# A change to a kernel

A Trainium2 kernel in raw Bass. Each change is traced through the code before it is run; then its result is given, and at the end why.

## The inputs

From the reference program:

~~~python
D_MODEL = 1024
BATCH = 1
SEQ = 256
DEPTH = 1
DEC_BATCH = 8
DEC_SEQ = 1
PAST_LEN = 2048
PAGE_SIZE = 128
HEAD_DIM = 64
N_HEADS = 8
ATTN_W = N_HEADS * HEAD_DIM
N_IDX_HEADS = 8
IDX_DIM = 64
TOPK_MAX = 256
N_MEM = 256
N_MEM_HEADS = 4
MEM_W = N_MEM_HEADS * HEAD_DIM
CONV_W = 256
CONV_K = 3
N_BRANCH = 3
N_GROUPS = 4
EXPERTS_PER_GROUP = 8
N_EXPERTS = N_GROUPS * EXPERTS_PER_GROUP
TOP_E = 2
D_EXPERT = 256
ROPE_THETA = 10000.0
ALPHA = (2.0 * DEPTH) ** 0.25
BETA = (8.0 * DEPTH) ** -0.25
QBLOCK = 32
LN_EPS = 1e-5
NEG = -1e30
SPLIT_SIZES = (CONV_W, CONV_W, CONV_W, ATTN_W, ATTN_W, ATTN_W,
               N_IDX_HEADS * IDX_DIM, IDX_DIM, N_IDX_HEADS, MEM_W, N_BRANCH * D_MODEL)
D_IN = sum(SPLIT_SIZES)
kernel_name = "hybrid_conv_dsa_mem_hiermoe_step"
~~~

The reference program's inputs, by name, type and shape:

~~~text
x_prompt: float32 [1, 256, 1024]
x_sample: float32 [8, 1, 1024]
mem_prompt: float32 [1, 256, 1024]
cache_k: float32 [1, 160, 128, 8, 64]
cache_v: float32 [1, 160, 128, 8, 64]
cache_k_idx: float32 [1, 160, 128, 64]
state_conv: float32 [1, 8, 2, 256]
cache_mem_k: float32 [1, 8, 256, 4, 64]
cache_mem_v: float32 [1, 8, 256, 4, 64]
page_table: int32 [8, 16]
w_in: float32 [1, 1024, 6216]
b_gate: float32 [1, 3072]
conv_w: float32 [1, 3, 256]
w_br_conv: float32 [1, 256, 1024]
w_br_attn: float32 [1, 512, 1024]
w_br_mem: float32 [1, 256, 1024]
w_o: float32 [1, 1024, 1024]
w_mem_k: float32 [1, 1024, 256]
w_mem_v: float32 [1, 1024, 256]
ln1_g: float32 [1, 1024]
ln1_b: float32 [1, 1024]
w_group: float32 [1, 1024, 4]
b_group: float32 [1, 4]
w_expert: float32 [1, 1024, 32]
b_expert: float32 [1, 32]
w_up: float32 [1, 32, 1024, 512]
w_down: float32 [1, 32, 256, 1024]
ln2_g: float32 [1, 1024]
ln2_b: float32 [1, 1024]
~~~

## The kernel

This version passes the check below. Parts that the changes do not touch are left out, as marked.

~~~python
from contextlib import ExitStack
import concourse.bass as bass
import numpy as np
from concourse import mybir
F32 = mybir.dt.float32
I32 = mybir.dt.int32
U32 = mybir.dt.uint32
ALU = mybir.AluOpType
ACT = mybir.ActivationFunctionType
AX = mybir.AxisListType
D = 1024
KT = D // 128
SEQ, NS = 256, 8
PAST, PAGE = 2048, 128
NPG = PAST // PAGE
POOL_PAGES = NS * NPG * 5 // 4
H, HD = 8, 64
NMH = 4
AW = H * HD
U0, CB0, CC0, Q0, K0, V0, QI0, KI0, WI0, QM0, G0 = 0, 256, 512, 768, 1280, 1792, 2304, 2816, 2880, 2888, 3144
DIN = G0 + 3 * D
TOPP = SEQ // 4
TOPS = 256
NE, GRP, EPG, DE = 32, 4, 8, 256
CAP = 32
QUADS = NE // 4
ROUNDS = -(-(SEQ + NS) // CAP)
NEG = -1e30
DROPPED = -3e38
ALPHA = 2.0 ** 0.25
EPS = 1e-5
TW = 288
CHUNKS = [(QI0, 512), (KI0, G0 - KI0), (Q0, 512), (K0, 512), (V0, 512), (U0, 512), (CC0, 256)]
MEMC = len(CHUNKS)
NT = 3 * KT
TOK = SEQ + NS
NU_GATE = 2 * (MEMC + 1)
NU_BR = NU_GATE + NT // 2
NU_WO = NU_BR + 4
NU1 = NU_WO + 4
SLOTS1, SLOTS = 4, 12
NWS = 8
UPS, WPQ = 4, 6
WIDE = 4096
PAIRS = QUADS // 2
PC = 8 * CAP
XBANK = (6, 7, 5, 3)
TBANK = (5, 3)
HEAD_TILES = ((12,), (13, 14), (15, 16), (17,), (18,), (19,), (20,), (21,), (22,), (23,), (), ())
TOPK_ROUNDS = ((0, 6), (6, 11), (11, 16))
RING6 = (0, 1, 3, 4, 5, 6)
UNIT = 2048
BITS = 31
# ... lines 54 to 94 left out
def layer(nc, a, o):
# ... lines 96 to 98 left out
    with ctx:
        def sb(name, words, dt=F32):
            return ctx.enter_context(nc.sbuf_tensor(name, [128, words], dt))
        def sem(name):
            return ctx.enter_context(nc.semaphore(name))
# ... lines 104 to 115 left out
        bank = [ctx.enter_context(nc.psum_tensor(f"bank{i}", [128, 512], F32)) for i in range(8)]
        def c(name):
            at, w = where[name]
            return cst[:, at:at + w]
# ... lines 120 to 128 left out
        def gate_bank(n):
            return 5 if n % 2 == 0 else 4 if n < 4 else 6
        def slot(n):
            return ring[:, n * UNIT:(n + 1) * UNIT]
# ... lines 133 to 165 left out
        def mi(words):
            at = used[0]
            used[0] += words
            assert used[0] <= 2600, used[0]
            return misc[:, at:at + words]
# ... lines 171 to 185 left out
        def sp_(n):
            at = spare[0]
            spare[0] += n
            assert spare[0] <= 6912
            return gate_t[:, at:at + n]
# ... lines 191 to 203 left out
        def cols(col):
            return lambda t: proj[0:(128 if t < 2 else NS), t, col:col + 128]
        T_JOBS = [((lambda k: lambda t: memtok[:, t, 128 * k:128 * k + 128])(k), False, [(memT[:, k, :], 0, 256)])
# ... lines 207 to 213 left out
        NTA = len(T_JOBS)
        T_JOBS += [((lambda i: lambda t: tmp[:, t, 128 * i:128 * i + 128])(i), False, [(mkT[:, i, :], 0, 256)])
                   for i in range(2)]
        NTJ = len(T_JOBS)
        SA_VALUES, SA_ALL = 9, 10
        OUT_V = 16 * 6
# ... lines 220 to 231 left out
        SG = work[:, 6400:7168].rearrange("p (t n) -> p t n", t=3)
        th, hm = work[:, 7168:7424], work[:, 7424:7680]
        GT = [work[:, 264 * i:264 * i + 264] for i in range(2)]
# ... lines 235 to 237 left out
        def wide(i):
            return ring[:, i * WIDE:(i + 1) * WIDE]
# ... lines 240 to 242 left out
        mem_in, small_in, cmk_in, cmv_in = sem("mem_in"), sem("small_in"), sem("cmk_in"), sem("cmv_in")
        knew_in, kg_in, vg_in, xres_in, ln_in = (sem(n) for n in ("knew_in", "kg_in", "vg_in", "xres_in", "ln_in"))
        ln2_in = sem("ln2_in")
        unit_in = [sem(f"unit_in{i}") for i in range(SLOTS1 + 4)]
# ... lines 247 to 257 left out
        bias_ready = sem("bias_ready")
        at_s, at_m, at_e, at_p, at_t, at_pt, at_v, at_oe = (sem(n) for n in (
            "at_s", "at_m", "at_e", "at_p", "at_t", "at_pt", "at_v", "at_oe"))
        sa_d, sa_p, sa_a = sem("sa_d"), sem("sa_p"), sem("sa_a")
        br_ps, br_done, att_ready = sem("br_ps"), sem("br_done"), sem("att_ready")
# ... lines 263 to 282 left out
        def unit_slot(n):
            return n % SLOTS1 if n < NU_WO else 8 + n - NU_WO
        def unit_sem(n):
            return unit_in[n % SLOTS1 if n < NU_WO else SLOTS1 + n - NU_WO]
# ... lines 287 to 310 left out
        UC = []
# ... lines 312 to 330 left out
            def expert_unit(w, u, e0):
                d = wslot[w].rearrange("p (j n) -> p j n", j=4)
                if u < UPS:
                    s = w_up[bass.ds(e0, 4), :, :].rearrange("j (p r) n -> p j (r n)", p=128)
                    at = 1024 * u
                else:
                    s = w_dn[bass.ds(e0, 4), :, :].rearrange("j (p r) n -> p j (r n)", p=128)
                    at = 1024 * (u - UPS)
                sp.dma_start(d, s[:, :, at:at + 1024]).then_inc(quad_in[w], 16)
# ... lines 340 to 361 left out
        def _(pe):
            mm = nc.tensor.matmul
            def tr(out, in_, n=128):
                return nc.tensor.transpose(out, in_, ident[0:n, 0:n])
# ... lines 366 to 382 left out
            def search_step():
                pe.wait_ge(cnt_sb, step[0] + 1)
                mm(bank[6][:, 0:1], c("block"), small[:, 0:1], start=True, stop=True).then_inc(cnt_ps, 1)
                step[0] += 1
# ... lines 387 to 412 left out
            def query_turn():
                pe.wait_ge(proj_free, 2)
                for h in range(H):
                    tr(bank[7][:, 8 * h:8 * h + 8], qi_twice[0:NS, 128 * h:128 * h + 128], NS)
                for t in range(2):
                    tr(bank[7][:, 256 + 128 * t:384 + 128 * t], ki2[:, t, :])
                mm(bank[6][:, 0:8], c("rep16")[0:NS, :], proj[0:NS, 2, WI0:WI0 + 8], start=True, stop=True)\
                    .then_inc(rep_ps, 1)
            def key_turn(g):
                if g == 0:
                    pe.wait_ge(rep_sb, 1)
                    pe.wait_ge(kidx_in, 16)
                else:
                    pe.wait_ge(kt_sb, g)
                for i in range(4):
                    last = tr(bank[7][:, 128 * i:128 * i + 128],
                              kidx[:, 8 * g + 2 * i:8 * g + 2 * i + 2, :].rearrange("p j d -> p (j d)"))
                last.then_inc(kt_ps, 1)
            def key_scores(g):
                pe.wait_ge(kt_sb, g + 1)
                if g:
                    pe.wait_ge(ks_sb, g)
                for i in range(4):
                    last = mm(bank[6][:, 128 * i:128 * i + 128], kt4[g % 2][:, 128 * i:128 * i + 128], QB,
                              start=True, stop=True)
                last.then_inc(ks_ps, 1)
            def first_keys(k):
                if k == 2:
                    query_turn()
                if k >= 4:
                    if k > 4:
                        key_scores(k - 5)
                    key_turn(k - 4)
            def more_keys(g0):
                def then(k):
                    if k >= 2:
                        if k > 2:
                            key_scores(g0 + k - 3)
                        key_turn(g0 + k - 2)
                return then
# ... lines 453 to 460 left out
            def new_key(k):
                if k == 1:
                    pe.wait_ge(rep_sb, 2)
                    mm(bank[7][:, 0:1], c("rep16")[0:NS, :], small[0:NS, 8:9], start=True, stop=True)
                    mm(bank[7][:, 256:512], c("rep16")[0:NS, :], proj[0:NS, 2, QM0:QM0 + 256], start=True, stop=True)\
                        .then_inc(rep_ps, 1)
                if k >= 2:
                    search_step()
            def odd_steps(k):
                if k % 2 == 1:
                    search_step()
# ... lines 472 to 500 left out
            def sample_max(s, heads):
                pe.wait_ge(sa_d, 6 * s + 1)
                tr(bank[7][0:heads, 0:128], mxs[:, 0:heads]).then_inc(sa_p, 1)
            def sample_spread(s, heads):
                pe.wait_ge(sa_d, 6 * s + 2)
                mm(bank[7][:, 128:128 + heads], mxw[0:heads, :], ident[0:heads, 0:heads], start=True, stop=True)\
                    .then_inc(sa_p, 1)
            def sample_sum(s, heads):
                pe.wait_ge(sa_d, 6 * s + 4)
                mm(bank[7][:, 136:136 + heads], c("block"), esum[:, 0:heads], start=True, stop=True).then_inc(sa_p, 1)
            def sample_values(s, heads, n_i, probs, vals):
                pe.wait_ge(sa_d, 6 * s + 5)
                for i in range(n_i):
                    for j in range(heads // 2):
                        last = mm(bank[7][32 * j:32 * j + 32, 384:512], probs(i)[:, 16 * j:16 * j + 32],
                                  vals(i)[:, 128 * j:128 * j + 128], start=(i == 0), stop=(i == n_i - 1))
                last.then_inc(sa_p, 1)
            def sample_turn(s, heads):
                pe.wait_ge(sa_d, 6 * s + 6)
                m = 16 * heads
                tr(bank[7][:, 0:m], vsb[0:m, :], m).then_inc(sa_p, 1)
            def mem_sample(k):
                search_step()
                if k == 1:
                    sample_max(0, NMH)
                if k == 3:
                    sample_spread(0, NMH)
                if k == 5:
                    sample_sum(0, NMH)
                if k == 7:
                    pe.wait_ge(cmv_in, 16)
                    sample_values(0, NMH, 16, lambda i: PB_mem[:, 32 * i:32 * i + 48], lambda i: cmem[1][:, i, :])
# ... lines 533 to 573 left out
            def index_scores(h):
                p0, b = 64 * (h % 2), bank[h % 2]
                if h >= 2:
                    pe.wait_ge(is_act, h - 1)
                for t in range(2):
                    last = mm(b[:, 256 * t:256 * t + 256], qiT[p0:p0 + 64, h // 2, 128 * t:128 * t + 128],
                              kiT[p0:p0 + 64, :], start=True, stop=True)
                last.then_inc(is_ps, 1)
# ... lines 582 to 614 left out
            def turn(n):
                pe.wait_ge(at_p, n + 1)
                if n >= 2:
                    pe.wait_ge(at_pt, n - 1)
                for t in range(2):
                    for kt in range(2):
                        last = tr(bank[2 + n % 2][:, 256 * kt + 128 * t:256 * kt + 128 * t + 128],
                                  P1[n % 3][:, 256 * t + 128 * kt:256 * t + 128 * kt + 128])
                last.then_inc(at_t, 1)
            def values(n):
                mem = n < NMH
                h = n if mem else n - NMH
                pe.wait_ge(at_pt, n + 1)
                p0 = 64 * (h % 2)
                if n >= 2 and n % 2 == 0:
                    pe.wait_ge(at_oe, n // 2)
                for kt in range(2):
                    v_ = mv_tok[:, kt, HD * h:HD * h + HD] if mem else proj[:, kt, V0 + HD * h:V0 + HD * h + HD]
                    last = mm(bank[4][p0:p0 + 64, 0:256], v_, P2[n % 2][:, 256 * kt:256 * kt + 256],
                              start=(kt == 0), stop=(kt == 1))
                last.then_inc(at_v, 1)
# ... lines 636 to 685 left out
            def wo(k):
                u = NU_WO + k // 2
                if k % 2 == 0:
                    pe.wait_ge(unit_sem(u), UC[u])
                return slot(unit_slot(u)).rearrange("p (k n) -> p k n", k=2)[:, k % 2, :]
            def wo_first(k):
                w = wo(k)
                pe.wait_ge(m_ready, k + 1)
                for dh in range(2):
                    last = mm(bank[dh][:, :], mT[k][:, 0:128], w[:, 512 * dh:512 * dh + 512],
                              start=(k == 0), stop=(k == KT - 1))
                return last
# ... lines 698 to 715 left out
            def h_turn(t):
                for k in range(KT):
                    last = tr(bank[5 + k // 4][:, 128 * (k % 4):128 * (k % 4) + 128], h3[:, t, 128 * k:128 * k + 128])
                    if k % 4 == 3:
                        last.then_inc(ht_ps, 1)
            def logits(t):
                m = 128 if t < 2 else NS
                for k in range(KT):
                    last = mm(bank[0][0:m, 36 * t:36 * t + 36], hT[:, k, 128 * t:128 * t + m], wr[:, k, :],
                              start=(k == 0), stop=(k == KT - 1))
                return last
# ... lines 727 to 784 left out
            def gate_turn(q):
                pe.wait_ge(pair_g, q // 2 + 1)
                for t in range(3):
                    m = 128 if t < 2 else NS
                    last = tr(bank[7][:, 128 * t:128 * t + m],
                              SG[0:m, t, 4 * CAP * (q % 2):4 * CAP * (q % 2) + 4 * CAP], m)
                last.then_inc(gt_ps, 1)
            def mid_turn(q):
                pe.wait_ge(up_h, q + 1)
                for f in range(2):
                    last = tr(bank[5][:, 128 * f:128 * f + 128], hmid[:, f::2])
                last.then_inc(ht2_ps, 1)
# ... lines 797 to 891 left out
        def _(act):
# ... lines 893 to 901 left out
            act.dma_start(brow[0:24, :], a["b_gate"][0].rearrange("(c p) -> c p", p=128)).then_inc(small_in, 16)
            with nc.allow_non_contiguous_dma(reason="six columns"):
                for cc in range(2):
                    act.dma_start(convw[:, 3 * cc:3 * cc + 3],
                                  a["conv_w"][0][:, 128 * cc:128 * cc + 128].rearrange("j p -> p j"))\
                        .then_inc(small_in, 16)
            act.dma_start(memtok, a["mem_prompt"][0].rearrange("(t p) n -> p t n", p=128)).then_inc(mem_in, 16)
            for g in range(16):
                act.wait_ge(kt_ps, g + 1)
                if g >= 2:
                    act.wait_ge(ks_ps, g - 1)
                act.activation(kt4[g % 2], bank[7][:, :], ACT.Copy).then_inc(kt_sb, 1)
            for i in range(2):
                act.dma_start(cmem[i].rearrange("p i n -> p (i n)"),
                              a[("cache_mem_k", "cache_mem_v")[i]][0].rearrange("b (l i) h d -> (b l) (i h d)", i=16))\
                    .then_inc((cmk_in, cmv_in)[i], 16)
            act.wait_ge(st_ps, 1)
            act.activation(stT, bank[7][:, 256:288], ACT.Copy)
            act.activation(bg, bank[7][:, 288:312], ACT.Copy, scale=0.5).then_inc(st_sb, 1)
            def turned(n):
                act.wait_ge(tr_ps, n + 1)
                b = bank[TBANK[n % 2]] if n < NTA else bank[2 + n % 2]
                for dst, lo, hi in T_JOBS[n][2]:
                    last = act.activation(dst, b[:, lo:hi], ACT.Copy)
                last.then_inc(tr_sb, 1)
            for n in range(NTA):
                if n == KT:
                    act.wait_ge(o_v, OUT_V)
                turned(n)
            def sample_exp(s, heads, n_i):
                act.wait_ge(sa_d, 6 * s + 3)
                act.activation(ssc[:, 0:n_i * heads], ssc[:, 0:n_i * heads], ACT.Exp).then_inc(sa_a, 1)
            sample_exp(0, NMH, 16)
            act.wait_ge(st_sb, 1)
            def gate_out(n):
                act.wait_ge(gate_ps, n + 1)
                if n == 18:
                    act.wait_ge(idx_ready, 1)
                act.activation(gate[n], bank[gate_bank(n)][:, 0:TOK], ACT.Tanh, bias=bg[:, n:n + 1], scale=0.5)\
                    .then_inc(act_gate, 1)
            gate_out(0)
            gate_out(1)
            turned(NTA)
            turned(NTA + 1)
            for n in range(2, 8):
                gate_out(n)
            def index_relu(h):
                act.wait_ge(is_ps, h + 1)
                if h == 0:
                    act.wait_ge(o_mem, 32)
                if h >= 2:
                    act.wait_ge(is_dve, h - 1)
                act.activation(tmp[:, h % 2, :], bank[h % 2][:, :], ACT.Relu, scale=0.125).then_inc(is_act, 1)
            index_relu(0)
            index_relu(1)
            gate_out(8)
            gate_out(9)
            for h in (2, 3, 4, 5):
                index_relu(h)
            gate_out(10)
            for h in (6, 7):
                index_relu(h)
            act.wait_ge(o_conv, 48)
            def exps(n):
                act.wait_ge(at_m, n + 1)
                st = 8 * (n % 3)
                for t in range(2):
                    s = P1[n % 3][:, 256 * t:256 * t + 256]
                    act.activation(s, s, ACT.Exp, bias=stats[:, st + t:st + t + 1],
                                   accum_out=stats[:, st + 2 + t:st + 3 + t]).then_inc(at_e, 1)
            exps(0)
            exps(1)
            for n in range(NMH + H):
                act.wait_ge(at_t, n + 1)
                if n >= 2:
                    act.wait_ge(at_v, n - 1)
                act.activation(P2[n % 2], bank[2 + n % 2][:, :], ACT.Copy).then_inc(at_pt, 1)
                if n == 0:
                    gate_out(11)
                for g in HEAD_TILES[n]:
                    gate_out(g)
                if n + 2 < NMH + H:
                    exps(n + 2)
            sample_exp(1, H, 17)
            act.wait_ge(sa_p, SA_VALUES)
            act.dma_start(xres[:, 0:2, :], a["x_prompt"][0].rearrange("(t p) n -> p t n", p=128)).then_inc(xres_in, 16)
            act.dma_start(xres[0:NS, 2, :], a["x_sample"].rearrange("b t n -> (b t) n")).then_inc(xres_in, 16)
            act.dma_start(lng, a["ln1_g"].broadcast_to([128, D])).then_inc(ln_in, 16)
            act.dma_start(lnb, a["ln1_b"].broadcast_to([128, D])).then_inc(ln_in, 16)
            act.dma_start(wr[:, :, 0:4], a["w_group"][0].rearrange("(k p) n -> p k n", p=128)).then_inc(ln_in, 16)
            act.dma_start(wr[:, :, 4:36], a["w_expert"][0].rearrange("(k p) n -> p k n", p=128)).then_inc(ln_in, 16)
            act.dma_start(rb[:, 0:4], a["b_group"].broadcast_to([128, 4])).then_inc(ln_in, 16)
            act.dma_start(rb[:, 4:36], a["b_expert"].broadcast_to([128, 32])).then_inc(ln_in, 16)
            act.wait_ge(xres_in, 32)
            act.activation(xres[:, 0:2, :], xres[:, 0:2, :], ACT.Copy, scale=ALPHA).then_inc(xr_ready, 1)
            act.activation(xres[0:NS, 2, :], xres[0:NS, 2, :], ACT.Copy, scale=ALPHA).then_inc(xr_ready, 1)
            def std(i, t):
                act.wait_ge(var_ready, i)
                m = 128 if t < 2 else NS
                act.activation(stats[0:m, 40 + t:41 + t], stats[0:m, 36 + t:37 + t], ACT.Sqrt).then_inc(std_ready, 1)
            def h_turned(i, t):
                for half in range(2):
                    act.wait_ge(ht_ps, i + half)
                    act.activation(hT[:, 4 * half:4 * half + 4, 128 * t:128 * t + 128],
                                   bank[5 + half][:, :].rearrange("p (k n) -> p k n", k=4), ACT.Copy).then_inc(ht_sb, 1)
            std(1, 0)
            std(2, 2)
            h_turned(1, 0)
            act.wait_ge(ht_ps, 3)
            act.activation(hT[:, :, 256:264], bank[7][:, 0:64].rearrange("p (k n) -> p k n", k=KT),
                           ACT.Copy).then_inc(ht_sb, 1)
            std(3, 1)
            h_turned(4, 1)
            act.wait_ge(mask_ready, 1)
            e_ = rt[:, 96:108].rearrange("p (t n) -> p t n", t=3)
            act.activation(e_, e_, ACT.Exp)
            e2 = rt[:, 108:111]
            act.activation(e2, e2, ACT.Exp).then_inc(exp_ready, 1)
            act.wait_ge(wo_ps, 3)
            act.dma_start(ln2g, a["ln2_g"].broadcast_to([128, D])).then_inc(ln2_in, 16)
            act.dma_start(ln2b, a["ln2_b"].broadcast_to([128, D])).then_inc(ln2_in, 16)
            act.wait_ge(route_ready, 1)
            def gathered(pair, half):
                for i in range(2):
                    act.wait_ge(gat_ps, 4 * pair + 2 * half + i + 1)
                    k = 4 * half + 2 * i
                    act.activation(xTe[pair % 2][:, k:k + 2, :].rearrange("p k n -> p (k n)"), bank[6 + i][:, :],
                                   ACT.Copy).then_inc(gat_sb, 1)
            gathered(0, 0)
            gathered(0, 1)
            for q in range(QUADS):
                act.wait_ge(used_w, WPQ * q + UPS)
                act.activation(th, bank[5][:, 0:256], ACT.Tanh, scale=0.5).then_inc(up_th, 1)
                act.wait_ge(gt_ps, q + 1)
                act.activation(GT[q % 2], bank[7][:, 0:264], ACT.Copy).then_inc(gt_sb, 1)
                if q + 2 < QUADS:
                    gathered(q // 2 + 1, q % 2)
                act.wait_ge(ht2_ps, q + 1)
                act.activation(hT2.rearrange("p f n -> p (f n)"), bank[5][:, 0:256], ACT.Copy).then_inc(ht2_sb, 1)
                act.wait_ge(used_w, WPQ * (q + 1))
                act.activation(Ysb[:, 0:512], bank[6][:, :], ACT.Copy).then_inc(y_act, 1)
            def more(it):
                act.wait_ge(more_gx, it + 1)
                for i in range(2):
                    act.activation(xTe[0][:, 4 * i:4 * i + 4, 0:128], bank[i][:, :].rearrange("p (k n) -> p k n", k=4),
                                   ACT.Copy)
                act.activation(GT[0], bank[4][:, 0:264], ACT.Copy).then_inc(more_xe, 1)
                act.wait_ge(used_w, WPQ * QUADS + WPQ * it + UPS)
                act.activation(th, bank[2][:, 0:256], ACT.Tanh, scale=0.5).then_inc(more_th, 1)
                act.wait_ge(more_ht, it + 1)
                act.activation(hT2.rearrange("p f n -> p (f n)"), bank[3][:, 0:256], ACT.Copy).then_inc(more_hts, 1)
                act.wait_ge(used_w, WPQ * QUADS + WPQ * it + WPQ)
                act.activation(Ysb[:, 0:512], bank[5][:, :], ACT.Copy)
                act.activation(Ysb[:, 512:1024], bank[6][:, :], ACT.Copy).then_inc(more_y, 1)
            most = act.value_load(cnt_u[0:1, 0:1], min_val=0, max_val=SEQ + NS)
            with act.If(most > CAP):
                with act.Fori(0, ROUNDS - 1) as r:
                    with act.Fori(0, QUADS) as q:
                        more(QUADS * r + q)
            for t in range(3):
                act.wait_ge(var_ready, 4 + t)
                m = 128 if t < 2 else NS
                act.activation(stats[0:m, 40 + t:41 + t], stats[0:m, 36 + t:37 + t], ACT.Sqrt).then_inc(std_ready, 1)
        @block.gpsimd
        def _(pool):
            pool.dma_start(page_sb[:, :], a["page_table"].rearrange("b (g o) -> (b g) o", o=1)).then_inc(page_in, 16)
            pool.wait_ge(page_in, 16)
            pool.wait_ge(unit_sem(1), UC[1])
            pool.indirect_dma_start(kidx.rearrange("p j d -> p (j d)"), None,
                                    a["cache_k_idx"][0].rearrange("g j d -> g (j d)"),
                                    bass.IndirectOffsetOnAxis(ap=page_sb[:, 0:1], axis=0)).then_inc(kidx_in, 16)
            def tiles(dst):
                return dst.rearrange("(t p) n -> p t n", p=128)
            pool.wait_ge(proj_free, 2)
            pool.dma_start(tiles(o["kidx_prompt"]), proj[:, 0:2, KI0:KI0 + HD]).then_inc(o_v, 16)
            pool.dma_start(o["kidx_sample"], proj[0:NS, 2, KI0:KI0 + HD]).then_inc(o_v, 16)
            pool.wait_ge(proj_free, 4)
            pool.dma_start(tiles(o["k_prompt"]), proj[:, 0:2, K0:K0 + AW]).then_inc(o_v, 16)
            pool.dma_start(o["k_sample"], proj[0:NS, 2, K0:K0 + AW]).then_inc(o_v, 16)
            pool.wait_ge(proj_free, 5)
            pool.dma_start(tiles(o["v_prompt"]), proj[:, 0:2, V0:V0 + AW]).then_inc(o_v, 16)
            pool.dma_start(o["v_sample"], proj[0:NS, 2, V0:V0 + AW]).then_inc(o_v, 16)
            pool.wait_ge(proj_free, 7)
            pool.dma_start(o["conv_prompt"], proj[126:128, 1, U0:U0 + 256]).then_inc(o_conv, 16)
            pool.dma_start(o["conv_sample"][:, 1, :], proj[0:NS, 2, U0:U0 + 256]).then_inc(o_conv, 16)
            pool.dma_start(o["conv_sample"][:, 0, :], a["state_conv"][0][:, 1, :]).then_inc(o_conv, 16)
            pool.wait_ge(tr_ps, NTA)
            pool.wait_ge(qr_ps, 1)
            pool.memset(knew, 0.0).then_inc(new_zero, 1)
            pool.memset(vnew, 0.0).then_inc(new_zero, 1)
            pool.wait_ge(new_zero, 2)
            pool.dma_start(knew[0:128:16, :], proj[0:NS, 2, K0:K0 + AW]).then_inc(knew_in, 16)
            pool.dma_start(vnew[0:128:16, :], proj[0:NS, 2, V0:V0 + AW]).then_inc(knew_in, 16)
            pool.wait_ge(proj_free, MEMC + 1)
            pool.dma_start(tiles(o["memk_prompt"]), mk_tok).then_inc(o_mem, 16)
            pool.dma_start(tiles(o["memv_prompt"]), mv_tok).then_inc(o_mem, 16)
            pool.wait_ge(idx_ready, 1)
            ck = a["cache_k"][0].rearrange("g j h d -> (g j) (h d)")
            cv = a["cache_v"][0].rearrange("g j h d -> (g j) (h d)")
            for i in range(16):
                pool.indirect_dma_start(Kg[:, i, :], None, ck,
                                        bass.IndirectOffsetOnAxis(ap=idx_sb[:, i:i + 1], axis=0)).then_inc(kg_in, 16)
            pool.wait_ge(sa_p, 4)
            for i in range(16):
                pool.indirect_dma_start(Vg[:, i, :], None, cv,
                                        bass.IndirectOffsetOnAxis(ap=idx_sb[:, i:i + 1], axis=0)).then_inc(vg_in, 16)
            pool.wait_ge(m_ready, KT)
            pool.memset(h3[:, 2, :], 0.0).then_inc(pad_h, 1)
            pool.wait_ge(y_ready, 1)
            pool.dma_start(o["y_prompt"][0:128, :], y3[:, 0, :]).then_inc(out_done, 16)
            pool.wait_ge(y_ready, 2)
            pool.dma_start(o["y_prompt"][128:256, :], y3[:, 1, :]).then_inc(out_done, 16)
            pool.wait_ge(y_ready, 3)
            pool.dma_start(o["y_sample"], y3[0:NS, 2, :]).then_inc(out_done, 16)
            pool.wait_ge(o_v, 16 * 6)
            pool.wait_ge(o_conv, 48)
            pool.wait_ge(o_mem, 32)
            pool.wait_ge(out_done, 48)
        @block.vector
        def _(dve):
            V = nc.vector
            counts = {}
            def link(ins, s=dchain):
                counts[s.name] = counts.get(s.name, 0) + 1
                ins.then_inc(s, 1)
                dve.wait_ge(s, counts[s.name])
            def tt(out, x, y, op, s=dchain):
                link(V.tensor_tensor(out, x, y, op), s)
            def ts(out, x, s1, s2=None, op0=ALU.mult, op1=None, s=dchain):
                if op1 is None:
                    link(V.tensor_scalar(out, x, s1, None, op0), s)
                else:
                    link(V.tensor_scalar(out, x, s1, s2, op0, op1), s)
            link(V.memset(xT[:, :, 264:288], 0.0), zero_pad)
            V.memset(PB_mem[:, 512:528], 0.0)
            link(V.memset(PB_new, 0.0))
            for i, p in enumerate((0, 2)):
                dve.wait_ge(xt_ps, p + 1)
                link(V.tensor_copy(xT[:, 2 * p:2 * p + 2, 0:256],
                                   bank[XBANK[p]][:, :].rearrange("p (k n) -> p k n", k=2)), xt_sb)
            dve.wait_ge(xt_ps, 5)
            link(V.tensor_copy(xT[:, :, 256:264], bank[2][:, 0:64].rearrange("p (k n) -> p k n", k=KT)), xt_sb)
            dve.wait_ge(cst_in, 16)
            cos = c("cos").rearrange("p (t n) -> p t n", t=3)
            sin = c("sin").rearrange("p (t n) -> p t n", t=3)
            def heads_of(ap):
                return ap.rearrange("p (h d) -> p h d", d=HD)
            def rope(out, x, m, t, w, buf):
                n = w // HD
                x_, o_, b_ = heads_of(x), heads_of(out), heads_of(buf)
                cb = cos[0:m, t, :].unsqueeze(1).broadcast_to([m, n, HD])
                s_lo = sin[0:m, t, 0:32].unsqueeze(1).broadcast_to([m, n, 32])
                s_hi = sin[0:m, t, 32:64].unsqueeze(1).broadcast_to([m, n, 32])
                V.tensor_tensor(b_[:, :, 0:32], x_[:, :, 32:64], s_lo, ALU.mult)
                link(V.tensor_tensor(b_[:, :, 32:64], x_[:, :, 0:32], s_hi, ALU.mult))
                tt(o_, x_, cb, ALU.mult)
                tt(o_, o_, b_, ALU.add)
            def samples_in(i):
                col, w = CHUNKS[i]
                for j in range(4):
                    ins = V.tensor_copy(proj[0:NS, 2, col + j * w // 4:col + (j + 1) * w // 4],
                                        bank[4 + i % 2][32 * j:32 * j + NS, 0:w // 4])
                return ins
            def evacuate(i):
                dve.wait_ge(unit_used, 2 * i + 2)
                bk = [bank[2 * (i % 2 if i < MEMC else 0) + t] for t in range(2)]
                if i == MEMC:
                    for t in range(2):
                        V.tensor_copy(mv_tok[:, t, :], bk[t][:, 256:512])
                        ins = V.tensor_copy(mk_tok[:, t, :], bk[t][:, 0:256])
                    link(ins, proj_free)
                    return
                col, w = CHUNKS[i]
                link(samples_in(i))
                if col in (QI0, Q0, K0):
                    for t in range(2):
                        rope(proj[:, t, col:col + w], bk[t][:, 0:w], 128, t, w, tmp[:, t, :])
                    rope(tmp[0:NS, 0, :], proj[0:NS, 2, col:col + w], NS, 2, w, tmp[0:NS, 1, :])
                    link(V.tensor_copy(proj[0:NS, 2, col:col + w], tmp[0:NS, 0, :]), proj_free)
                elif col == KI0:
                    for t in range(2):
                        V.tensor_copy(proj[:, t, WI0:WI0 + 264], bk[t][:, 64:328])
                        rope(proj[:, t, KI0:KI0 + HD], bk[t][:, 0:HD], 128, t, HD, tmp[:, t, 0:HD])
                        for d in range(2):
                            link(V.tensor_copy(ki2[:, t, HD * d:HD * d + HD], proj[:, t, KI0:KI0 + HD]))
                    rope(tmp[0:NS, 0, 0:HD], proj[0:NS, 2, KI0:KI0 + HD], NS, 2, HD, tmp[0:NS, 1, 0:HD])
                    link(V.tensor_copy(proj[0:NS, 2, KI0:KI0 + HD], tmp[0:NS, 0, 0:HD]), proj_free)
                elif col == CC0:
                    for t in range(2):
                        tt(proj[:, t, U0:U0 + 256], bk[t][:, 0:256], proj[:, t, U0:U0 + 256], ALU.mult)
                    tt(proj[0:NS, 2, U0:U0 + 256], proj[0:NS, 2, CC0:CC0 + 256], proj[0:NS, 2, U0:U0 + 256],
                       ALU.mult, proj_free)
                else:
                    V.tensor_copy(proj[:, 0, col:col + w], bk[0][:, 0:w])
                    link(V.tensor_copy(proj[:, 1, col:col + w], bk[1][:, 0:w]), proj_free)
            evacuate(0)
            twice = qi_twice[0:NS, :].rearrange("p (h r d) -> p h r d", h=H, r=2)
            for r in range(2):
                link(V.tensor_copy(twice[:, :, r, :], heads_of(proj[0:NS, 2, QI0:QI0 + 512])))
            evacuate(1)
            delta = c("delta")
            dve.wait_ge(rep_ps, 1)
            link(V.tensor_copy(kiT, bank[7][:, 256:512]))
            ts(small[:, 16:24], bank[6][:, 0:8], float(8 ** -0.5))
            ts(small[:, 16:24], small[:, 16:24], 0.125)
            tt(Wsel.rearrange("p (h b) -> p h b", h=H), small[:, 16:24].unsqueeze(2).broadcast_to([128, H, NS]),
               delta.unsqueeze(1).broadcast_to([128, H, NS]), ALU.mult)
            link(V.memset(QB, 0.0))
            link(V.tensor_copy(QB[0:64, 0:64], bank[7][0:64, 0:64]))
            link(V.tensor_copy(QB[64:128, 64:128], bank[7][64:128, 0:64]), rep_sb)
            def key_weights(g):
                dve.wait_ge(ks_ps, g + 1)
                w8 = Wsel.unsqueeze(1).broadcast_to([128, 8, 64])
                link(V.scalar_tensor_tensor(weighted, bank[6][:, :].rearrange("p (j n) -> p j n", j=8), 0.0, w8,
                                            ALU.max, ALU.mult), ks_sb)
                link(V.tensor_reduce(score[:, 8 * g:8 * g + 8], weighted, AX.X, ALU.add))
            for g in range(4):
                key_weights(g)
            evacuate(2)
            for g in range(4, 10):
                key_weights(g)
            evacuate(3)
            for g in range(10, 16):
                key_weights(g)
            q_s = heads_of(proj[0:NS, 2, QI0:QI0 + 512])
            tt(heads_of(kt4[0][0:NS, :]), q_s, proj[0:NS, 2, KI0:KI0 + HD].unsqueeze(1).broadcast_to([NS, H, HD]), ALU.mult)
            link(V.tensor_reduce(small[0:NS, 24:32], heads_of(kt4[0][0:NS, :]), AX.X, ALU.add))
            ts(small[0:NS, 24:32], small[0:NS, 24:32], 0.0, 0.125, ALU.max, ALU.mult)
            ts(small[0:NS, 32:40], proj[0:NS, 2, WI0:WI0 + 8], float(8 ** -0.5))
            tt(small[0:NS, 24:32], small[0:NS, 24:32], small[0:NS, 32:40], ALU.mult)
            link(V.tensor_reduce(small[0:NS, 8:9], small[0:NS, 24:32], AX.X, ALU.add), rep_sb)
            evacuate(4)
            dve.wait_ge(rep_ps, 2)
            snew = small[:, 1:2]
            link(V.tensor_copy(snew, bank[7][:, 0:1]))
            link(V.tensor_copy(qmrep, bank[7][:, 256:512]))
            last_pg = c("last")
            count, need, sgn, mag, cand, tb = (small[:, i:i + 1] for i in (0, 2, 3, 4, 5, 6))
            tt(small[:, 7:8], snew, last_pg, ALU.mult)
            ts(small[:, 9:10], last_pg, 1.0, None, ALU.subtract)
            tt(small[:, 10:11], small[:, 7:8], small[:, 9:10], ALU.add)
            link(V.tensor_copy(score[:, 128:129], small[:, 10:11]))
            def count_ge(src, thr):
                link(V.tensor_scalar(gt, src, thr, 0.0, ALU.is_ge, ALU.add, accum_out=count), cnt_sb)
            other = PAST + 1 - TOPS + 1
            asked = [0]
            def ask():
                if asked[0] == 0:
                    count_ge(score, 0.0)
                else:
                    ts(cand.bitcast(U32), mag.bitcast(U32), 1 << (BITS - asked[0]), None, ALU.bitwise_or)
                    count_ge(sgnd, cand)
                asked[0] += 1
            def take():
                dve.wait_ge(cnt_ps, asked[0])
                total = bank[6][:, 0:1]
                if asked[0] > 1:
                    ts(tb.bitcast(U32), total, need, float(1 << (BITS + 1 - asked[0])), ALU.is_ge, ALU.mult)
                    tt(mag.bitcast(U32), mag.bitcast(U32), tb.bitcast(U32), ALU.bitwise_or)
                    return
                ts(small[:, 11:12], total, float(TOPS), None, ALU.is_ge)
                ts(sgn, small[:, 11:12], 2.0, -1.0, ALU.mult, ALU.add)
                ts(need, small[:, 11:12], float(TOPS - other), float(other), ALU.mult, ALU.add)
                ts(sgnd[:, 0:128], score[:, 0:128], sgn)
                tt(small[:, 7:8], small[:, 7:8], sgn, ALU.mult)
                tt(sgnd[:, 128:129], small[:, 7:8], small[:, 9:10], ALU.add)
                link(V.memset(mag, 0.0))
            def key_dot(i, heads, qr, key, pr, s=dchain):
                tt(pr[:, 0:heads * HD], key, qr, ALU.mult)
                link(V.tensor_reduce(ssc[:, heads * i:heads * i + heads], heads_of(pr[:, 0:heads * HD]), AX.X, ALU.add), s)
            def mem_dot(i):
                key_dot(i, NMH, qmrep, cmem[0][:, i, :], mprod[i % 2])
            def sample_max(heads, n_i, bias):
                s_ = ssc[:, 0:n_i * heads]
                if bias is None:
                    ts(s_, s_, 0.125)
                else:
                    link(V.scalar_tensor_tensor(s_.rearrange("p (i h) -> p i h", h=heads),
                                                s_.rearrange("p (i h) -> p i h", h=heads), 0.125,
                                                bias.unsqueeze(2).broadcast_to([128, n_i, heads]), ALU.mult, ALU.add))
                link(V.tensor_reduce(mxs[:, 0:heads], s_.rearrange("p (i h) -> p h i", h=heads), AX.X, ALU.max), sa_d)
            def sample_spread(s, heads):
                dve.wait_ge(sa_p, 5 * s + 1)
                link(V.tensor_reduce(mxb[0:heads, :], bank[7][0:heads, 0:128].rearrange("p (b l) -> p b l", l=16),
                                     AX.X, ALU.max))
                link(V.tensor_copy(mxw[0:heads, :].rearrange("p (b l) -> p b l", l=16),
                                   mxb[0:heads, :].unsqueeze(2).broadcast_to([heads, NS, 16])), sa_d)
            def sample_shift(s, heads, n_i):
                dve.wait_ge(sa_p, 5 * s + 2)
                s3 = ssc[:, 0:n_i * heads].rearrange("p (i h) -> p i h", h=heads)
                tt(s3, s3, bank[7][:, 128:128 + heads].unsqueeze(1).broadcast_to([128, n_i, heads]), ALU.subtract, sa_d)
            def sample_sum(s, heads, n_i):
                dve.wait_ge(sa_a, s + 1)
                link(V.tensor_reduce(esum[:, 0:heads], ssc[:, 0:n_i * heads].rearrange("p (i h) -> p h i", h=heads),
                                     AX.X, ALU.add), sa_d)
            def sample_probs(s, heads, n_i, parts):
                dve.wait_ge(sa_p, 5 * s + 3)
                link(V.reciprocal(rsum[:, 0:heads], bank[7][:, 136:136 + heads]))
                s3 = ssc[:, 0:n_i * heads].rearrange("p (i h) -> p i h", h=heads)
                tt(s3, s3, rsum[:, 0:heads].unsqueeze(1).broadcast_to([128, n_i, heads]), ALU.mult)
                for dst, i0, i1 in parts:
                    n = (i1 - i0) * heads
                    tt(dst[:, 0:8 * n].rearrange("p (s b) -> p s b", b=8),
                       ssc[:, i0 * heads:i1 * heads].unsqueeze(2).broadcast_to([128, n, 8]),
                       delta.unsqueeze(1).broadcast_to([128, n, 8]), ALU.mult, sa_d if i1 == n_i else dchain)
            def sample_out(s, heads):
                dve.wait_ge(sa_p, 5 * s + 4)
                m = 16 * heads
                link(V.tensor_copy(vsb[0:m, :], bank[7][0:m, 384:512]), sa_d)
            def sample_place(s, heads, dst, end):
                dve.wait_ge(sa_p, 5 * s + 5)
                o_ = bank[7][:, 0:16 * heads].rearrange("p (c n) -> p c n", n=32)
                link(V.tensor_copy(dst[0:64, :, 256:264], o_[0:64, :, 0:8]))
                link(V.tensor_copy(dst[64:128, :, 256:264], o_[64:128, :, 8:16]), end)
            def conv_start(cc):
                z, y = zc[:, cc, 0:258], convT[:, cc, 0:256]
                ts(y, z[:, 0:256], convw[:, 3 * cc:3 * cc + 1])
            def conv_tap(cc, j):
                z, y = zc[:, cc, 0:258], convT[:, cc, 0:256]
                link(V.scalar_tensor_tensor(y, z[:, j:j + 256], convw[:, 3 * cc + j:3 * cc + j + 1], y, ALU.mult, ALU.add))
            def conv_gate(cc):
                y = convT[:, cc, 0:256]
                tt(y, y, cbT[:, cc, 0:256], ALU.mult)
            def conv_samples(cc):
                w = [convw[:, 3 * cc + j:3 * cc + j + 1] for j in range(3)]
                zs, ys = zc[:, cc, 258:266], convT[:, cc, 256:264]
                ts(ys, stT[:, 8 * cc:8 * cc + 8], w[0])
                link(V.scalar_tensor_tensor(ys, stT[:, 16 + 8 * cc:24 + 8 * cc], w[1], ys, ALU.mult, ALU.add))
                link(V.scalar_tensor_tensor(ys, zs, w[2], ys, ALU.mult, ALU.add))
                tt(ys, ys, cbT[:, cc, 256:264], ALU.mult)
# ... lines 1332 to 1422 left out
            def paired(x):
                return x.rearrange("p (c g r) -> p c r g", c=4, r=2)
            def straight(x):
                return x.rearrange("p (c r g) -> p c r g", c=4, r=2)
# ... lines 1427 to 1452 left out
            def topk_round(i):
                t, r = i // (TOPP // 8), i % (TOPP // 8)
                link(V.max(stats[:, 24:32], mbias[:, t, :]))
                link(V.match_replace(mbias[:, t, :], stats[:, 24:32], mbias[:, t, :], DROPPED))
                if r == TOPP // 8 - 1:
                    ts(mbias[:, t, :], mbias[:, t, :], DROPPED / 1.5, NEG, ALU.is_gt, ALU.mult)
                    tt(mbias[:, t, :], mbias[:, t, :], causal[:, t, :], ALU.add)
            def softmax(n):
                dve.wait_ge(at_s, n + 1)
                s = P1[n % 3]
                if n >= 3:
                    dve.wait_ge(at_t, n - 2)
                st = stats[:, 8 * (n % 3):8 * (n % 3) + 8]
                if n < NMH:
                    ts(s, bank[n % 2][:, :], 0.125)
                else:
                    link(V.scalar_tensor_tensor(s, bank[n % 2][:, :], 0.125, mbias.rearrange("p t n -> p (t n)"),
                                                ALU.mult, ALU.add))
                link(V.tensor_reduce(st[:, 0:2], s.rearrange("p (t n) -> p t n", t=2), AX.X, ALU.max, negate=True), at_m)
            def normalise(n):
                dve.wait_ge(at_e, 2 * n + 2)
                st = stats[:, 8 * (n % 3):8 * (n % 3) + 8]
                link(V.reciprocal(st[:, 4:6], st[:, 2:4]))
                s = P1[n % 3]
                for t in range(2):
                    link(V.tensor_scalar(s[:, 256 * t:256 * t + 256], s[:, 256 * t:256 * t + 256], st[:, 4 + t:5 + t],
                                         None, ALU.mult), at_p if t else dchain)
            def head_out(n):
                dve.wait_ge(at_v, n + 2)
                dst = memoT[:, n // 2, 0:256] if n < NMH else attnT[:, (n - NMH) // 2, 0:256]
                link(V.tensor_copy(dst, bank[4][:, 0:256]), at_oe)
            def merge(j):
                br, n = j // KT, j % KT
                dve.wait_ge(br_ps, j + 1)
                g_ = (gate[n], mT[n], gate[KT + n])[br]
                link(V.scalar_tensor_tensor(g_, g_, 1.0, bank[5 + j % 2][:, 0:TOK], ALU.add, ALU.mult), br_done)
                if br:
                    tt(mT[n], mT[n], gate[(br - 1) * KT + n], ALU.add, m_ready if br == 2 else dchain)
# ... lines 1491 to 1493 left out
            for n in range(NMH + H):
# ... lines 1495 to 1500 left out
                if n == 3:
                    dve.wait_ge(kg_in, 16 * 16)
                    dve.wait_ge(knew_in, 32)
                if n == 10:
# ... lines 1505 to 1537 left out
            def ln_stats(x3, t, base):
                m = 128 if t < 2 else NS
                st = stats[0:m, 0:12]
                for i in range(2):
                    link(V.bn_stats(st[:, 6 * i:6 * i + 6], x3[0:m, t, 512 * i:512 * i + 512]))
                link(V.bn_aggr(stats[0:m, 44 + 2 * t:46 + 2 * t], st))
                ts(stats[0:m, 36 + t:37 + t], stats[0:m, 45 + 2 * t:46 + 2 * t], EPS, None, ALU.add, s=var_ready)
            def ln_finish(x3, t, turn_, lng, lnb, done_sem):
                m = 128 if t < 2 else NS
                x_ = x3[0:m, t, :]
                link(V.scalar_tensor_tensor(x_, x_, stats[0:m, 44 + 2 * t:45 + 2 * t], lng[0:m, :],
                                            ALU.subtract, ALU.mult))
                dve.wait_ge(std_ready, turn_)
                link(V.reciprocal(stats[0:m, 40 + t:41 + t], stats[0:m, 40 + t:41 + t]))
                link(V.scalar_tensor_tensor(x_, x_, stats[0:m, 40 + t:41 + t], lnb[0:m, :], ALU.mult, ALU.add), done_sem)
            def residual(t):
                for dh in range(2):
                    cs = slice(512 * dh, 512 * dh + 512)
                    link(V.scalar_tensor_tensor(h3[:, t, cs], bank[2 * t + dh][:, :], 0.5, xres[:, t, cs],
                                                ALU.mult, ALU.add))
# ... lines 1558 to 1592 left out
            def b3(x, n):
                return x.unsqueeze(2).broadcast_to([128, 3, n])
            def one_hot(out, x, mx, n, rank, t_):
                link(V.tensor_reduce(mx, x, AX.X, ALU.max))
                tt(t_, x, b3(mx, n), ALU.is_equal)
                tt(t_, t_, c(rank).unsqueeze(1).broadcast_to([128, 3, n]), ALU.mult)
                link(V.tensor_reduce(w3, t_, AX.X, ALU.max))
                tt(out, t_, b3(w3, n), ALU.is_equal)
# ... lines 1601 to 1638 left out
            def slots_of(pair):
                pos8 = posm[:, :, 8 * pair:8 * pair + 8]
                for t in range(3):
                    link(V.tensor_tensor(s8[:, t], pos8[:, t].unsqueeze(2).broadcast_to([128, 8, CAP]), io8,
                                         ALU.is_equal), pair_s if t == 2 else dchain)
            def gates_of(pair):
                gat8 = gatew[:, :, 8 * pair:8 * pair + 8]
                for t in range(3):
                    link(V.tensor_tensor(g8[:, t], gat8[:, t].unsqueeze(2).broadcast_to([128, 8, CAP]), s8[:, t],
                                         ALU.mult), pair_g if t == 2 else dchain)
# ... lines 1649 to 1719 left out
def kernel(**inputs):
# ... lines 1721 to 1726 left out
    for n, v in arrays.items():
        feed[f"in_{n}"] = v
        a[n] = nc.dram_tensor(f"in_{n}", v.shape, mybir.dt.from_np(v.dtype), kind="ExternalInput").ap()
# ... lines 1730 to 1735 left out
    for n, s, _ in shapes:
        o[n] = nc.dram_tensor(f"out_{n}", s, F32, kind="ExternalOutput").ap()
# ... lines 1738 to 1741 left out
~~~

## The check

Each version is built for the chip and then run in the instruction-level simulator with its race detector on. The run must end, and the outputs must be finite and agree with the reference within bounds. A version can fail by a data race, a semaphore race, a deadlock, NaN or inf, wrong values, a read of memory that it has not written, or a refusal by the build. The simulator fills memory that was never written with NaN and refuses most reads of bytes that still belong to an earlier tile.

## Change 1, to the kernel above

~~~diff
--- before.py
+++ after.py
@@ -1099,10 +1099,14 @@
             ck = a["cache_k"][0].rearrange("g j h d -> (g j) (h d)")
             cv = a["cache_v"][0].rearrange("g j h d -> (g j) (h d)")
             for i in range(16):
+                if i >= 2:
+                    pool.wait_ge(kg_in, 16 * (i - 1))
                 pool.indirect_dma_start(Kg[:, i, :], None, ck,
                                         bass.IndirectOffsetOnAxis(ap=idx_sb[:, i:i + 1], axis=0)).then_inc(kg_in, 16)
             pool.wait_ge(sa_p, 4)
             for i in range(16):
+                if i % 2 == 0:
+                    pool.wait_ge(at_t, 3 + i // 2)
                 pool.indirect_dma_start(Vg[:, i, :], None, cv,
                                         bass.IndirectOffsetOnAxis(ap=idx_sb[:, i:i + 1], axis=0)).then_inc(vg_in, 16)
             pool.wait_ge(m_ready, KT)
~~~

### Trace

1. The diff, by hunk.
   - Kg loop: for `i >= 2` the Pool queue gains `pool.wait_ge(kg_in, 16 * (i - 1))` before each indirect gather into `Kg[:, i, :]`. It touches semaphore `kg_in`, with values 16 to 224.
   - Vg loop: for even `i` the Pool queue gains `pool.wait_ge(at_t, 3 + i // 2)`. It touches semaphore `at_t`, with values 3 to 10.
   - No buffer, bank, shape or operand changes.

2. Values of the first wait. Trips `i=0` and `i=1` issue with no wait. At `i=2` the wait is 16, at `i=3` 32, at `i=8` 112, and at `i=15` 224. Each gather carries `.then_inc(kg_in, 16)`, so at trip `i` exactly `i` gathers are issued, worth 16·i. The wait asks for 16·(i−1), one gather less than the total, so the count can always be reached. Nothing in this loop can hang.

3. Which increments meet that wait? At `i=2`, gathers 0 and 1 can both be in flight: nothing stands between their issues. Both increment `kg_in`, and the wait is for 16. Gather 0 finishing gives 16, gather 1 finishing alone gives 16, and a mix of engine completions, for example 9 from gather 0 and 7 from gather 1, also gives 16. The Trainium skill's page on DMA says that the 16 engines finish independently and that two DMAs in flight sharing one semaphore let the later one's early completions fill the earlier one's count.

4. Is there another order between gathers 0 and 1? Both are issued from the Pool queue, but that page also says that being on the same queue does not order the writes of two DMAs, and that nothing orders DMAs across the engines. Their issue order therefore does not say whose increments arrive first. The `i=2` wait has no unique set of increments behind it.

5. A middle trip: at `i=8` the wait is 112 with gathers 0 to 7 issued, worth 128. The wait before gather 7 was for 96 with seven issued. That wait leaves 16 units outstanding, which may belong to any of the gathers still unfinished, and gather 7 adds 16 more. The same ambiguity holds, and it holds at `i=15` with 240 issued and 224 awaited.

6. Does any data depend on the early wait? Gather `i` writes `Kg[:, i, :]`, a slice of its own, and reads `idx_sb[:, i:i + 1]`, guarded by `idx_ready`. The vector queue reads only after `dve.wait_ge(kg_in, 16 * 16)`, the full 256. No byte is read early because of step 3, so values and NaN are not at stake; the fault lies in the semaphore itself.

7. How do the printed DMA waits of the kernel before the change compare? `o_v` is awaited at 96 of 96, `o_conv` at 48 of 48, `o_mem` at 32 of 32, `knew_in` at 32 of 32, `xres_in` at 32 of 32, and `kg_in` at 256 of 256. Ring loads use a semaphore per slot through `unit_sem`, and the quads use `quad_in[w]`. A partial count with a second DMA in flight is new among these lines.

8. The second hunk: can `at_t` reach 10? `turn(n)` ends in `last.then_inc(at_t, 1)`, and the head loops run over `NMH + H` = 12 turns, so the count can reach 12. All increments come from the tensor queue, whose matmuls complete in program order, so 3, 4, …, 10 each name one turn, 2 to 9.

9. Could the second hunk close a cycle? The last pair, `i=14` and `i=15`, wait for turn 9. Turn 9 needs `at_p` 10, from `normalise(9)`, which needs exps and scores of head 9. A cycle would need one of those to stand behind `vg_in`. The only printed use of `vg_in` is its increment; its waits are in left-out lines, as are the body of the `n == 10` branch and the PE call of sample 1's values. At `n == 10` on the vector queue a wait would come late in the head loop, but whether `normalise(9)` precedes it is not printed. Scalar's `sample_exp(1, H, 17)` and `SA_VALUES` wait come after all 12 heads, so they show no cycle.

10. Could the Kg throttle delay its consumer for ever? The vector wait at `n == 3` for 256 needs all 16 gathers, and past Pool's earlier waits, which the change does not touch, these wait only on each other's increments and on `idx_ready`. The Kg waits precede the `at_t` waits in Pool order, so no circle forms there.

11. Weighing. The new `kg_in` waits at `i=2` to 14 units later are met by interchangeable increments of unordered DMAs on every schedule, and come first in Pool order. The `at_t` waits show no fault in the printed lines. What remains open is whether the detector treats gathers on one Pool queue as ordered. The forecast is a semaphore race reported on `kg_in`, first at the wait for 16.

Verdict before the run: it fails with a semaphore race (chance of passing: 20 in 100).

### Result

The version failed with a semaphore race.

~~~text
SemaphoreRace: Pool (I-3296) waits for semaphore $112 kg_in >= 16, which can be met by Pool (I-3290) (incremented it to 16) and also by Pool (I-3293) (incremented it to 32): on hardware the wait may pass after either.
~~~

## Trying a fix

Step 3 found this fault: $112 `kg_in` >= 16 at `i=2` is met by I-3290 or by I-3293, gathers 0 and 1. A repair must await every increment issued so far, while still holding two gathers in flight; waiting once per pair needs no second semaphore.

~~~diff
--- before.py
+++ after.py
@@ -1100,6 +1100,6 @@
             cv = a["cache_v"][0].rearrange("g j h d -> (g j) (h d)")
             for i in range(16):
-                if i >= 2:
-                    pool.wait_ge(kg_in, 16 * (i - 1))
+                if i >= 2 and i % 2 == 0:
+                    pool.wait_ge(kg_in, 16 * i)
                 pool.indirect_dma_start(Kg[:, i, :], None, ck,
                                         bass.IndirectOffsetOnAxis(ap=idx_sb[:, i:i + 1], axis=0)).then_inc(kg_in, 16)
~~~

At even `i` exactly `i` gathers have been issued, so 16·i needs every one, and later increments are ordered after the wait. At most two gathers stay in flight, and the vector wait for 256 is unchanged. The remaining risk is a cycle through `at_t` and a left-out wait on `vg_in`; sample 1's values come after scalar's twelve heads, so a wait placed beside them would be harmless. Chance of passing: 88 in 100.

The patched version passed the check.

The pass confirms that waiting for 16·`i` at even `i` removes the race on `kg_in`, and that the kept `at_t` waits end without deadlock in this run; the patched version was not run on a chip. "A repair must await every increment issued so far" is too strong: by the rule below, one semaphore per parity would also do, with the reader waiting for the full count of both; that form was not run. The patch cures the fault but gives up overlap across pairs. The place of the `vg_in` wait remains a guess, in step 9 as in the try, since no printed line shows it.

## Why change 1 failed

The deciding rule is settled from the tools' source: an increment that a wait does not count is safe when it is ordered after the wait, or after the increments that the wait counted. Gather 1's increment had neither order. Before the change, the only printed wait on `kg_in` was `dve.wait_ge(kg_in, 16 * 16)`, which counts all 256, so it left no increment uncounted.

On a chip the early wait could pass after either gather, but each gather writes its own `Kg[:, i, :]` and the printed reader waits for 256. By the printed code no data would be harmed.

The trace in hindsight. The forecast was right, and steps 3 and 4 decided it. Step 11's "i=2 to 14 units later" is miscounted: the new waits stand at trips 2 to 15, fourteen in all. The result settles the doubt in step 11: the detector does not take the completion increments of gathers 0 and 1 as ordered, although both were issued from the Pool queue. Step 9 left a possible cycle through `vg_in` open because its waits are not printed. The patched version keeps the `at_t` waits, and its pass shows no deadlock in the simulator.

To carry over. When a throttle is added to a loop of DMAs that share one semaphore, compare each wait with the total of the increments that are not ordered after it: if the total is larger and the uncounted increments are not ordered after the counted ones either, different increments can meet the wait, even if the final reader waits for the full count.
